# A change to a kernel

A Trainium2 kernel in raw Bass. Each change is traced through the code before it is run; then its result is given, and at the end why.

## The inputs

From the reference program:

~~~python
D_MODEL = 1024
BATCH = 1
SEQ = 256
DEPTH = 2
N_MEM = 256
HEAD_DIM = 64
MIX_WIDTH = D_MODEL
MEM_HEADS = 4
MEM_WIDTH = MEM_HEADS * HEAD_DIM
MAIN_WIDTH = MIX_WIDTH - MEM_WIDTH
SB_HEADS = MAIN_WIDTH // HEAD_DIM
CONV_WIDTH = 3
D_FF = -(-8 * D_MODEL // (3 * 256)) * 256
N_A_LAYERS = DEPTH // 2
N_B_LAYERS = DEPTH - N_A_LAYERS
BLOCK_Q = 128
EPS = 1e-6
DEPTH_2 = 1
GRID_W = 64
CTX_LEN = 256
N_MOD = 6
SGU_WIDTH = 1024
SGU_CHUNK = 128
SGU_GROUPS = 8
SGU_GROUP_DIM = SGU_WIDTH // SGU_GROUPS
GLA_HEADS = 4
GLA_KEY_DIM = D_MODEL // 2
GLA_VAL_DIM = D_MODEL
GLA_HEAD_K = GLA_KEY_DIM // GLA_HEADS
GLA_HEAD_V = GLA_VAL_DIM // GLA_HEADS
GLA_RANK = 16
GLA_GATE_NORMALIZER = 16.0
GLA_CHUNK = 64
D_FF_2 = 2816
CONV_K = 3
IN_SPLITS = (SGU_WIDTH, SGU_WIDTH, GLA_KEY_DIM, GLA_VAL_DIM, D_MODEL, D_MODEL, GLA_KEY_DIM, GLA_VAL_DIM, 2 * GLA_RANK)
D_IN = sum(IN_SPLITS)
OFF_KVG = sum(IN_SPLITS[:6])
_drawn_inputs = setup_inputs
def setup_inputs(seed=0):
    out = dict(first_inputs(seed))
    for name, value in second_inputs(seed + 1).items():
        if name != "x":
            out[name + "_2"] = value
    return out
def setup_inputs(seed=0):
    import zlib
    import numpy as np
    out = dict(_drawn_inputs(seed))
    spreads = {}
    factors = {'kv_norm': 17.176,
     'ffn_norm': 3.302,
     'mem_norm': 8.0,
     'final_norm': 2.761,
     'ctx_2': 3.027,
     'c_ctx_2': 4.365,
     'b_ada_2': 5.273,
     'sgu_ln_g_2': 26.73,
     'sgu_ln_b_2': 200.0,
     'sgu_b_2': 13.506,
     'gla_w2_2': 3.039,
     'gla_b2_2': 8.0,
     'gla_norm_g_2': 15.176,
     'ffn_conv_b_2': 64.0,
     'norm2_g_2': 5.302}
    for name, (base, spread) in spreads.items():
        noise = np.random.default_rng([zlib.crc32(name.encode()), seed]).standard_normal(out[name].shape)
        drawn = base * np.exp(spread * noise) if base else spread * noise
        out[name] = __import__('jax').numpy.asarray(drawn.astype(out[name].dtype))
    for name, factor in factors.items():
        out[name] = (out[name] * factor).astype(out[name].dtype)
    return out
~~~

## The kernel

This version passes the check below. Parts that the changes do not touch are left out, as marked.

~~~python
from contextlib import ExitStack, contextmanager
import numpy as np
import concourse.bass as bass
from concourse import mybir
P = 128
D = 1024
KC = D // P
T = 256
TT = T // P
FF = 2816
FC = FF // P
HD = 64
MAIN = 768
MC = MAIN // P
SBH = MAIN // HD
MEMH = 4
NMOD = 48
GH = 4
GCH = 64
GN = T // GCH
ROWS, COLS = 4, 64
RANK = 16
EPS = 1e-6
RING = 4
RAW = 6
# ... lines 26 to 28 left out
ACT = mybir.ActivationFunctionType
ALU = mybir.AluOpType
AX = mybir.AxisListType.X
EN = mybir.EngineType
ENGINES = [EN.PE, EN.Activation, EN.DVE, EN.Pool, EN.SP]
FFN_SLOTS = 3 * FC
N_SLOTS = (2 * (2 + 2) + 20 + KC + FFN_SLOTS + 12 + KC + KC + FFN_SLOTS + NMOD + 13
           + 8 + 8 + 1 + 4 + 4 + 8 + 8 + 8 + 8 + 3 * KC + FFN_SLOTS)
VEC_PARTS = [("mem_norm", 8), ("mix0", 8), ("mix1", 8), ("kv", 8), ("ffn0", 8), ("ffn1", 8), ("final", 8),
             ("norm1", 8), ("norm2", 8), ("final2", 8), ("conv", 3 * MC), ("b_ada", NMOD),
             ("gla_b2", 2 * GH), ("gla_g", 8), ("fconv", 9 * FC), ("fconv_b", FC), ("c", 16)]
VEC_AT, VEC_N = {}, 0
# ... lines 41 to 43 left out
class Mark:
    def __init__(self, counter, n, loop):
        self.counter, self.n, self.loop = counter, n, loop
    def value(self):
        if self.loop is None:
            return self.n
        per = self.loop.per.get(self.counter, 0)
        if self.loop.open:
            return self.n + self.loop.i * per
        return self.n + (self.loop.count - 1) * per
class Counter:
    def __init__(self, sem):
        self.sem, self.n, self.loop = sem, 0, None
    def after(self, instruction):
        instruction.then_inc(self.sem, 1)
        self.n += 1
        return Mark(self, self.n, self.loop)
    def last(self):
        return Mark(self, self.n, self.loop)
class Loop:
    def __init__(self, i, count, per):
        self.i, self.count, self.per, self.open = i, count, per, True
def wait(engine, *marks):
    for m in marks:
        if m is not None:
            engine.wait_ge(m.counter.sem, m.value())
def build(nc, stream, vec, xT, memT, ctxT, sq_consts, masks, scan_mask, sgu_bc, sgu_wT, gla_w2, out):
    pe, act, dve, pool, sp = nc.tensor, nc.scalar, nc.vector, nc.gpsimd, nc.sync
    with ExitStack() as ctx:
        def sb(name, shape, dt=F32):
            return ctx.enter_context(nc.sbuf_tensor(name, shape, dt))
        def sem(name):
            return ctx.enter_context(nc.semaphore(name))
# ... lines 77 to 79 left out
        X = sb("X", [P, KC, T])
        H = (sb("H_hi", [P, KC, T], F32R), sb("H_lo", [P, KC, T], F32R))
        Y = (sb("Y_hi", [P, KC, T], F32R), sb("Y_lo", [P, KC, T], F32R))
        SQ = sb("SQ", [P, KC, T])
        RS = sb("RS", [P, 2, T])
        G = (sb("G_hi", [P, T], F32R), sb("G_lo", [P, T], F32R))
        GF = sb("GF", [P, 2, T])
# ... lines 87 to 89 left out
        V = sb("V", [P, VEC_N])
        MOD = sb("MOD", [P, NMOD, 2])
        GS = sb("GS", [P, 3, KC])
        CW = sb("CW", [P, KC, P], F32R)
        ROWS4 = sb("ROWS4", [4, 512])
        EPS_COL = sb("EPS_COL", [P, 1])[:]
        CSF = sb("CSF", [P, KC, 2])
        small = sb("small", [P, 64])
        W2 = sb("W2", [P, 512])
        LR = sb("LR", [P, T])
        ARENA = sb("ARENA", [P, 24832])
        def area(at, *shape):
            n = int(np.prod(shape))
            assert at + n <= 24832
            v = ARENA[:, at:at + n]
            if len(shape) == 1:
                return v
            names = "abc"[:len(shape)]
            return v.rearrange(f"p ({' '.join(names)}) -> p {' '.join(names)}",
                               **{names[i]: shape[i] for i in range(1, len(shape))})
        PS = ctx.enter_context(nc.psum_tensor("PS", [P, 8, 512], F32))
# ... lines 111 to 114 left out
        hi, lo, used = Counter(sem("split_hi")), Counter(sem("split_lo")), Counter(sem("slot_used"))
        cP, cA, cD, cG = (Counter(sem(f"{e}_steps")) for e in ("pe", "act", "dve", "pool"))
        fetched = Counter(None)
        counters = [fetched, hi, lo, used, cP, cA, cD, cG]
        @contextmanager
        def loop(count, slots, act_steps, dve_steps, pool_steps=0):
            per = {fetched: slots, hi: slots, lo: slots, used: slots, cA: act_steps, cD: dve_steps,
                   cG: pool_steps}
            assert slots % RING == 0 and slots % RAW == 0
            start = [c.n for c in counters]
            with nc.Fori(0, count, engines=ENGINES) as i:
                this = Loop(i, count, per)
                for c in counters:
                    c.loop = this
                yield i
            this.open = False
            for c, n in zip(counters, start):
                c.loop = None
                assert c.n - n == per.get(c, 0), (c.sem, c.n - n, per.get(c, 0))
                c.n = n + count * per.get(c, 0)
        def load():
            n = fetched.n
            fetched.n += 1
            if n >= N_SLOTS:
                return
            this = lo.loop
            step = 0 if this is None else this.i * this.per[lo]
            if n >= RAW:
                sp.wait_ge(lo.sem, step + (n - RAW + 1))
            sp.dma_start(raw[n % RAW][:], stream[n] if this is None else
                         stream[bass.ds(step + n, 1)].rearrange("a p n -> (a p) n")).then_inc(loaded[n % RAW], 16)
        def refill():
            load()
            n = hi.n
            if n >= N_SLOTS:
                return
            r, q, this = n % RING, n % RAW, hi.loop
            step = 0 if this is None else this.i * this.per[hi]
            act.wait_ge(loaded[q], (0 if this is None else this.i * (16 * this.per[hi] // RAW))
                        + 16 * (n // RAW + 1))
            if n >= RING:
                act.wait_ge(used.sem, step + (n - RING + 1))
            m = hi.after(act.activation(w_hi[r][:], raw[q][:], ACT.Copy))
            wait(dve, m)
            lo.after(dve.tensor_tensor(w_lo[r][:], raw[q][:], w_hi[r][:], ALU.subtract))
        def slot():
            n = used.n
            pe.wait_ge(lo.sem, n + 1 + (0 if used.loop is None else used.loop.i * used.loop.per[used]))
            return n % RING
        free = {b: [] for b in range(8)}
        def claim(*banks):
            for b in banks:
                wait(pe, *free[b])
                free[b] = []
        def emptied(banks, *marks):
            for b in banks:
                free[b] = list(marks)
        def mm3(o, wh, wl, xh, xl, start, stop):
            pe.matmul(o, wh, xh, start=start, stop=False, skip_group_check=True)
            pe.matmul(o, wh, xl, start=False, stop=False, skip_group_check=True)
            return pe.matmul(o, wl, xh, start=False, stop=stop, skip_group_check=True)
        def mm(o, w, x, start=True, stop=True):
            return pe.matmul(o, w, x, start=start, stop=stop, skip_group_check=True)
        def tall_slot(o, h, ready=()):
            r = slot()
            for k in range(KC):
                if ready:
                    wait(pe, ready[k])
                w = slice(k * P, (k + 1) * P)
                last = mm3(o, w_hi[r][:, w], w_lo[r][:, w], h[0][:, k], h[1][:, k], k == 0, k == KC - 1)
            return used.after(last)
        def wide_slot(outs, h, width, part):
            r = slot()
            per = D // width
            for kk in range(per):
                k = part * per + kk
                w = slice(kk * width, (kk + 1) * width)
                for t, o in enumerate(outs):
                    tk = slice(t * P, (t + 1) * P)
                    mm(o, h[0][:, k, tk], w_hi[r][:, w], k == 0, False)
                    mm(o, h[1][:, k, tk], w_hi[r][:, w], False, False)
                    last = mm(o, h[0][:, k, tk], w_lo[r][:, w], False, k == KC - 1)
            return used.after(last)
        def gain(name, c):
            at = VEC_AT[name] + c
            return V[:, at:at + 1]
        def fence(*engines):
            for e in engines:
                wait(e, cA.last(), cD.last(), cG.last())
        def run(tasks):
            while tasks:
                try:
                    next(tasks[0])
                    return
                except StopIteration:
                    tasks.pop(0)
        def finish(tasks):
            while tasks:
                run(tasks)
        def project(count, h, evac, bg=None, ready=(), bg_steps=1, then=None):
            def one(i, straight):
                b = used.n % RING
# ... lines 217 to 239 left out
        def project_tokens(width, h, dst, banks, bg=None, bg_steps=1):
            claim(*banks)
            for part in range(KC * width // D):
                m = wide_slot([PS[:, b, 0:width] for b in banks], h, width, part)
                if part == KC * width // D - 1:
                    wait(act, m)
                    m = cA.after(act.activation(dst, PS[:, banks[0]:banks[1] + 1, 0:width], ACT.Copy))
                    emptied(banks, m)
                refill()
                for _ in range(bg_steps):
                    run(bg)
            return m
        def at_chunk(buf, i):
            if type(i) is int:
                return buf[:, i]
            return buf[:, bass.ds(i, 1)].rearrange("p a t -> p (a t)")
        def copy_out(buf, before=None):
            def evac(i, o, m):
                wait(act, m, before)
                return [cA.after(act.activation(at_chunk(buf, i), o, ACT.Copy))]
            evac.steps = (1, 0)
            return evac
        def split(src, dst, ready, shift=None, low=None):
            wait(act, ready)
            if shift is None:
                a = cA.after(act.activation(dst[0], src, ACT.Copy))
                if low is not None:
                    wait(pool, a, ready)
                    return cG.after(pool.tensor_tensor(dst[1], src, dst[0], ALU.subtract))
                wait(dve, a, ready)
                return cD.after(dve.tensor_tensor(dst[1], src, dst[0], ALU.subtract))
            a = cA.after(act.activation(dst[0], src, ACT.Identity, bias=shift))
            wait(dve, a, ready)
            return cD.after(dve.scalar_tensor_tensor(dst[1], src, shift, dst[0], ALU.add, ALU.subtract))
        def power(dst, src, scale, m):
            wait(act, m)
            m = cA.after(act.activation(dst, src, ACT.Ln, bias=EPS_COL, scale=scale))
            wait(act, m)
            return cA.after(act.activation(dst, dst, ACT.Exp, scale=-0.5))
        def squares(src, ready, at=SQ):
            marks = []
            for c in range(0, KC, 2):
                wait(act, *(ready[c:c + 2] if type(ready) is list else [ready]))
                m = cA.after(act.activation(at[:, c:c + 2], src[:, c:c + 2], ACT.Square))
                marks += [m, m]
            return marks
        def sum_squares(marks, b=4, at=SQ):
            claim(b)
            for k in range(KC):
                wait(pe, marks[k])
                last = mm(PS[:, b, 0:T], ONES, at[:, k], k == 0, k == KC - 1)
            return cP.after(last)
        def inverse_rms(m, dst, b=4):
            m = power(dst, PS[:, b, 0:T], 1.0 / D, m)
            emptied([b], m)
            return m
        def apply_norm(src, g, rs, m_rs, dst, shift=None, via=SQ):
            wait(dve, m_rs)
            marks, outs = [], []
            for c in range(KC + 1):
                if c < KC:
                    marks.append(cD.after(dve.scalar_tensor_tensor(via[:, c], src[:, c], g(c), rs,
                                                                   ALU.mult, ALU.mult)))
                if c:
                    k = c - 1
                    outs.append(split(via[:, k], (dst[0][:, k], dst[1][:, k]), marks[k], shift and shift(k),
                                      low="pool" if shift is None and k % 2 else None))
                yield
            return outs
        def whole(task, refills=0):
            left = KC + 1 - refills
            while True:
                left -= 1
                if refills and -refills <= left < 0:
                    refill()
                try:
                    next(task)
                except StopIteration as e:
                    return e.value
        def silu_set():
            act.preload_act_table(ACT.Silu)
        def exp_set():
            act.preload_act_table_set("natural_log_exp_and_others")
        MEM = area(0, KC, T)
# ... lines 324 to 327 left out
        for dst, src in ((mask_sb[:], masks), (scan_m[:], scan_mask), (W2[0:RANK, :], gla_w2[0]),
                         (W2[32:32 + RANK, :], gla_w2[1])):
            pool.dma_start(dst, src).then_inc(s_second, 16)
            n_second += 16
        IDENT, ONES, TRI = (consts[:, k * P:(k + 1) * P] for k in range(3))
        SEL = consts[0:4, 3 * P:]
# ... lines 334 to 349 left out
        sp.dma_start(X[:], xT).then_inc(s_x, 16)
        def modulation(g, rows=2, cols=3, held=False, bg=None):
            claim(rows)
            wait(pe, m_cw)
            for part in range(4):
# ... lines 355 to 363 left out
                if part < 3:
                    run(bg)
            def turn():
                wait(act, m, *mod_read[-1:])
                a = cA.after(act.activation(ROWS4[0:4, :], PS[0:4, rows, :], ACT.Copy))
# ... lines 369 to 385 left out
        KM = [area(19712 + 512 * l, 2, T) for l in range(2)]
        VM = [area(20736 + 512 * l, TT, 256) for l in range(2)]
# ... lines 388 to 390 left out
        dve.wait_ge(s_mem, 16)
        pool.wait_ge(s_mem, 16)
        mem_ready = apply_norm(MEM, lambda c: gain("mem_norm", c), RS[:, 0], m_rs, Y)
        mem_ready = whole(mem_ready)
        turn = modulation(1, rows=2, cols=3)
        next(turn)
        def first_norm():
            nonlocal h_ready
            wait(act, cD.last(), cG.last())
            act.wait_ge(s_x, 16)
            dve.wait_ge(s_x, 16)
            sq = squares(X, None)
            yield
            s = sum_squares(sq, 5)
            yield
            m_rs = inverse_rms(s, RS[:, 1], 5)
            yield
            h_ready = yield from apply_norm(X, lambda c: gain("mix0", c), RS[:, 1], m_rs, H)
        h_ready = None
        bg = [first_norm()]
# ... lines 411 to 415 left out
        finish(bg)
        def memory_attention(q, l, EX, PT, ready, bs, os, dst):
            wait(pe, ready)
            claim(*bs)
            for h in range(MEMH):
# ... lines 421 to 476 left out
        y_ready = [None] * KC
        def down(ready, first=False, final=False):
            r = slot()
            wait(pe, ready)
            for c in range(KC):
                w = slice(c * P, (c + 1) * P)
                last = mm3(PS[:, 4 + c // 2, (c % 2) * T:(c % 2 + 1) * T], w_hi[r][:, w], w_lo[r][:, w],
                           G[0][:], G[1][:], first and c % 2 == 0, final)
            return used.after(last)
        def hidden(d, after_down=None):
            wait(act, after_down)
            split(GF[:, 1], (G[0][:], G[1][:]), d)
        JB = 4
        def ffn(pair, ready, steps, last_loops=0, bg=None, tail=None):
            claim(0, 1, 2, 3)
            before = cD.last()
            hidden(pair(0, 0, before, ready))
            run(bg)
            claim(4, 5, 6, 7)
            before = cD.last()
            hidden(pair(1, 1, before, ()), down(before, first=True))
            refill()
            run(bg)
            loops = (FC - 2) // JB - last_loops
            with loop(loops, 3 * JB, JB * steps[0], JB * steps[1], JB * steps[2]) as i:
                for k in range(JB):
                    before = cD.last()
                    hidden(pair(i * JB + (2 + k), k % 2, before, ()), down(before))
                    refill()
            for j in range(2 + JB * loops, FC):
                before = cD.last()
                hidden(pair(j, j % 2, before, ()), down(before))
                refill()
                for _ in range(3):
                    run(tail)
            m = down(cD.last(), final=True)
            emptied(range(4), cA.last(), cD.last())
            refill()
            return m
        def swiglu_pair(j, parity, before, ready):
            gb, ub = 2 * parity, 2 * parity + 1
            m = tall_slot(PS[:, gb, 0:T], H, ready)
            wait(act, m, before)
            a = cA.after(act.activation(GF[:, 0], PS[:, gb, 0:T], ACT.Silu))
            refill()
            m = tall_slot(PS[:, ub, 0:T], H)
            wait(dve, m, a, before)
            d = cD.after(dve.tensor_tensor(GF[:, 1], PS[:, ub, 0:T], GF[:, 0], ALU.mult))
            refill()
            return d
        def add_down(m, scale=None):
            marks = []
            wait(dve, m)
            for c in range(0, KC, 2):
                b = 4 + c // 2
                if scale is None:
                    d = cD.after(dve.tensor_tensor(X[:, c:c + 2], PS[:, b].rearrange("p (a t) -> p a t", a=2),
                                                   X[:, c:c + 2], ALU.add))
                    marks += [d, d]
                else:
                    for k in (c, c + 1):
                        d = cD.after(dve.scalar_tensor_tensor(X[:, k], PS[:, b, (k % 2) * T:(k % 2 + 1) * T],
                                                              scale(k), X[:, k], ALU.mult, ALU.add))
                        marks.append(d)
                emptied([b], d)
            return marks
        class Residual:
            def __init__(self, scale=None):
                self.scale = scale
            def __call__(self, i, o, m):
                wait(dve, m)
                if self.scale is None:
                    d = cD.after(dve.tensor_tensor(X[:, i], o, X[:, i], ALU.add))
                else:
                    d = cD.after(dve.scalar_tensor_tensor(X[:, i], o, self.scale(i), X[:, i],
                                                          ALU.mult, ALU.add))
                self.added = d
                return [d]
            def square(self, i):
                wait(act, self.added)
                a = cA.after(act.activation(SQ[:, i], X[:, i], ACT.Square))
                wait(pool, a)
                if i:
                    wait(pool, self.sum)
                    a = cG.after(pool.tensor_tensor(SQ[:, 0], SQ[:, 0], SQ[:, i], ALU.add))
                self.sum = a
        def output_projection(y, ready, scale=None, bg=()):
            fence(act)
            res = Residual(scale)
            bg = list(bg)
            project(KC, y, res, bg, ready, then=res.square, bg_steps=1)
            finish(bg)
            claim(4)
            wait(pe, res.sum)
            return cP.after(mm(PS[:, 4, 0:T], ONES, SQ[:, 0]))
        QP = area(0, 2, T)
        CG = area(1024, MC, T)
        CU = area(5120, MC, T + 2)
        CV = area(6784, MC, T)
        m_pad = cD.after(dve.memset(CU[:, :, 0:2], 0.0))
        conv_ready = [None] * MC
        def tap3(t, c):
            at = VEC_AT["conv"] + t * MC + c
            return V[:, at:at + 1]
        def conv_input(i, o, m):
            wait(dve, m, c_ready[i])
            d = cD.after(dve.tensor_tensor(CU[:, i, 2:T + 2], o, CG[:, i], ALU.mult))
            cu_ready.append(d)
            return [d]
        def conv_taps(i):
            d = cu_ready[i]
            wait(act, d, m_pad)
            a = cA.after(act.activation(CV[:, i], CU[:, i, 0:T], ACT.Copy, scale=tap3(0, i)))
            wait(dve, a, d)
            for t in (1, 2):
                d = cD.after(dve.scalar_tensor_tensor(CV[:, i], CU[:, i, t:t + T], tap3(t, i), CV[:, i],
                                                      ALU.mult, ALU.add))
                if t == 1:
                    wait(dve, d)
            conv_ready[i] = d
        c_ready, cu_ready, gated = [], [], []
        def keep_c(i, o, m):
            wait(act, m)
            c_ready.append(cA.after(act.activation(CG[:, i], o, ACT.Copy)))
            return [c_ready[-1]]
        def gate_b(i, o, m):
            wait(dve, m, conv_ready[i])
            gated.append(cD.after(dve.tensor_tensor(CV[:, i], o, CV[:, i], ALU.mult)))
            return [gated[i]]
        def gated_split(i):
            y_ready[i] = split(CV[:, i], (Y[0][:, i], Y[1][:, i]), gated[i])
        fence(act)
        project(2, H, copy_out(QP), None, h_ready)
        bg = [memory_attention(QP, 0, area(8448, 8, T), area(10496, 4, 512), cA.last(),
                               (4, 5, 6, 7), (4, 5), Y)]
        project(MC, H, keep_c, bg)
        project(MC, H, conv_input, bg, then=conv_taps)
        project(MC, H, gate_b, bg, then=gated_split)
# ... lines 615 to 617 left out
        turn = modulation(2, rows=6, cols=7, held=True)
        ready = whole(apply_norm(X, lambda c: gain("ffn0", c), RS[:, 0], m_rs, H), 4)
# ... lines 620 to 623 left out
        KS = area(21760, MC, T)
        VS = area(23296, TT, MAIN)
        QB1 = area(0, KC, T)
        NB = 3 * P
        HG = 2
        NG = SBH // HG
        IN_FLIGHT = 3
        ZS = area(2048, IN_FLIGHT * HG, NB)
        LN = area(4352, IN_FLIGHT * HG, NB)
        AM = area(6656, SBH, NB)
        FMASK = area(11264, P)
        causal = mask_sb[:, 0]
        fence(pool)
        pool.wait_ge(s_second, n_second)
        m_am = cG.after(pool.memset(AM.bitcast(U32), 0))
        m_fm = cG.after(pool.tensor_copy(FMASK, causal))
        x_ready = add_down(m)
        sq = squares(X, x_ready)
        turn = modulation(3)
# ... lines 643 to 645 left out
        turn = modulation(4, rows=6, cols=7, held=True)
        h_ready = whole(apply_norm(X, lambda c: gain("mix1", c), RS[:, 0], m_rs, H), 4)
        next(turn)
        def kv_norm():
            nonlocal kv_ready
            fence(dve)
            kv_ready = yield from apply_norm(X, lambda c: gain("kv", c), RS[:, 0], m_rs, Y)
        fence(act)
        CTX, CSQ = area(15488, KC, T), area(17536, KC, T)
# ... lines 655 to 657 left out
        bg = [kv_norm()]
# ... lines 659 to 662 left out
        project(MC, H, copy_out(QB1), bg, bg_steps=2)
        m_q = cA.last()
        def in_flight(g):
            g = g % IN_FLIGHT
            return slice(g * HG, (g + 1) * HG)
# ... lines 668 to 764 left out
        def keep_k(i, o, m):
            wait(act, m)
            k_marks.append(cA.after(act.activation(KS[:, i], o, ACT.Copy)))
            return [k_marks[-1]]
# ... lines 769 to 771 left out
        project(MC, Y, keep_k, bg, kv_ready, bg_steps=2)
# ... lines 773 to 776 left out
        bg = [stick_output()]
        finish(bg)
        SH1, SC1, G1, SH2, SC2, G2 = (lambda c, b=0, k=k: MOD[:, 8 * k + c, b:b + 1] for k in range(6))
        def scaled_gain(i, k, b, name):
            at = VEC_AT[name]
            return cD.after(dve.scalar_tensor_tensor(GS[:, i], MOD[:, 8 * k:8 * k + 8, b], 1.0,
                                                     V[:, at:at + 8], ALU.add, ALU.mult))
# ... lines 784 to 801 left out
        def context_norm():
            nonlocal ctx_ready
            m_rs = m_ctx
            ctx_ready = yield from apply_norm(CTX, lambda c: GS[:, 0, c:c + 1], RS[:, 1], m_rs, Y,
                                              lambda c: SH1(c, 1), CSQ)
        m_ctx = ctx_ready = None
        fence(act)
        BC = area(20736, 3, D)
        WS = area(23808, KC, P)
# ... lines 811 to 814 left out
        turn = modulation(5, rows=6, cols=7, held=True)
        ready = whole(apply_norm(X, lambda c: gain("ffn1", c), RS[:, 0], m_rs, H), 4)
# ... lines 817 to 820 left out
        UB, VSB = area(0, KC, T), area(2048, TT, D)
        RB, GA = area(4096, KC, T), area(6144, KC, T)
        GB = area(8192, KC, T)
        KB, QB, VB = area(10240, GH, T), area(11264, GH, T), area(12288, TT, D)
        QD = area(14336, 2, GH, T)
        KI, KD = area(0, 2, GH, T), area(2048, 2, GH, T)
        CKI, CKD = area(6144, 2, GH, T), area(8192, 2, GH, T)
        ST = [area(at, 2 * GH, 256) for at in (16384, 18432, 0, 10240)]
        SC = KD
        LA = SQ[:].rearrange("p (d h) t -> p d h t", d=2)
        KDT = SQ[:].rearrange("p c (a t) -> p (c a) t", a=2)
        def lr_out(i, o, m):
            wait(act, m)
            return [cA.after(act.activation(LR[:], o, ACT.Copy))]
        def values(h, bg, steps=1):
            project_tokens(512, h, VB[:, :, 0:512], (0, 1), bg, steps)
            return project_tokens(512, h, VB[:, :, 512:1024], (2, 3), bg, steps)
# ... lines 838 to 849 left out
                marks.append(cD.after(dve.scalar_tensor_tensor(X[:, c], X[:, c], gain("final", c), RS[:, 0],
                                                               ALU.mult, ALU.mult)))
# ... lines 852 to 860 left out
        bg = [block1_end()]
        run(bg)
        project(1, Y, lr_out, bg, bg_steps=2)
        m_lr = cA.last()
        project(GH, Y, copy_out(KB), bg, bg_steps=2)
# ... lines 866 to 956 left out
        bg = [context_states()]
# ... lines 958 to 962 left out
        def spatial_gating():
# ... lines 964 to 997 left out
            for c in range(KC):
# ... lines 999 to 1012 left out
                for k in range(2):
                    m = cD.after(dve.tensor_tensor(
                        v4[:, k], PS[:, b, k * T:(k + 1) * T].rearrange("p (t q) -> p t q", t=TT),
                        bs[:, k].unsqueeze(1).to_broadcast([P, TT, P]), ALU.add))
                emptied([b], m)
                wait(dve, m)
# ... lines 1019 to 1022 left out
        bg = [spatial_gating()]
# ... lines 1024 to 1031 left out
        DEC = small[:, 32:64].rearrange("p (d h n) -> p d h n", d=2, h=GH)
        def linear_attention():
            fence(act)
            fence(dve)
            pool.wait_ge(s_second, n_second)
            m = yield from log_decays(KI, m_lr)
            for d in range(2):
                wait(dve, m)
                for hh in range(GH):
                    src, dst = KI[:, d, hh], LA[:, d, hh]
                    if d:
                        src, dst = src[:, ::-1], dst[:, ::-1]
                    m_la = cD.after(dve.tensor_tensor_scan(dst, scan_m[:], src, 0.0, ALU.mult, ALU.add))
                yield
            kds = []
            for d in range(2):
                e = 0 if d else GCH - 1
                b4 = LA[:, d].rearrange("p h (n t) -> p (h n) t", n=GN)
                k4 = KD[:, d].rearrange("p h (n t) -> p (h n) t", n=GN)
# ... lines 1051 to 1054 left out
                cA.after(act.activation(DEC[:, d].rearrange("p h n -> p (h n)"), b4[:, :, e], ACT.Exp,
                                        scale=1.0 / 16))
                kds.append(cA.after(act.activation(KD[:, d], KD[:, d], ACT.Exp, scale=1.0 / 16)))
                yield
            exps = []
            for d in range(2):
                cA.after(act.activation(QD[:, d], LA[:, d], ACT.Exp, scale=1.0 / 16))
                exps.append(cA.after(act.activation(KI[:, d], LA[:, d], ACT.Exp, scale=-1.0 / 16)))
                wait(dve, kds[d], m_kb)
                m_kd = cD.after(dve.tensor_tensor(KD[:, d], KD[:, d], KB, ALU.mult))
# ... lines 1065 to 1075 left out
            SCF = SC.rearrange("p d h (t c) -> p d (h t) c", t=TT)
            for d in range(2):
                bs = (4 + 2 * d, 5 + 2 * d)
                claim(*bs)
                for i in range(8):
                    tk = slice(i % 2 * P, (i % 2 + 1) * P)
# ... lines 1082 to 1090 left out
            wait(dve, m_sc)
            m_sc = cD.after(dve.tensor_tensor(SC[:, 0], SC[:, 0], SC[:, 1], ALU.add))
            wait(pe, m_t)
            wait(dve, cA.last())
            for n in range(GN - 1):
                m_st = None
                for i in range(2 * GH):
                    hh, d = i % GH, i // GH
                    b = 4 + i // 2
                    if i % 2 == 0:
                        claim(b)
                    cn = n if d == 0 else GN - 1 - n
                    t, o = cn // 2, GCH * (cn % 2)
                    last = mm(PS[:, b, (i % 2) * 256:(i % 2 + 1) * 256], KDT[o:o + GCH, i * TT + t],
                              VB[o:o + GCH, t, hh * 256:(hh + 1) * 256], i % 2 == 0, True)
                    if i % 2 == 0:
                        continue
                    m = cP.after(last)
                    wait(dve, m, states[n])
                    for k in (i - 1, i):
                        hh = k % GH
                        m_st = cD.after(dve.scalar_tensor_tensor(
                            ST[n + 1][:, k], ST[n][:, k], DEC[:, d, hh, cn:cn + 1],
                            PS[:, b, (k % 2) * 256:(k % 2 + 1) * 256], ALU.mult, ALU.add))
                    emptied([b], m_st)
                    if i % 4 == 3:
                        yield
                states.append(m_st)
            for hh in range(GH):
                b = 4 + hh
                claim(b)
                wait(pe, m_sc, *states[1:])
                for vc in range(2):
                    v = slice(hh * 256 + vc * P, hh * 256 + (vc + 1) * P)
                    for t in range(TT):
                        mm(PS[:, b, vc * T + t * P:vc * T + (t + 1) * P], VB[:, t, v],
                           SC[:, 0, hh, t * P:(t + 1) * P], vc == 0 and t == 0, False)
                    for d in range(2):
                        for n in range(GN):
                            cn = n if d == 0 else GN - 1 - n
                            last = mm(PS[:, b, vc * T + cn * GCH:vc * T + (cn + 1) * GCH],
                                      ST[n][:, d * GH + hh, vc * P:(vc + 1) * P],
                                      QD[:, d, hh, cn * GCH:(cn + 1) * GCH], False, True)
                m_o = cP.after(last)
                yield
# ... lines 1136 to 1142 left out
            for hh in range(GH):
                b = head_bank
                if hh % 2 == 0:
                    claim(b)
                wait(pe, msq)
                for vc in range(2):
                    last = mm(PS[:, b, (hh % 2) * T:(hh % 2 + 1) * T], ONES, SQ[:, 2 * hh + vc],
                              vc == 0, vc == 1)
                if hh % 2:
# ... lines 1152 to 1154 left out
                    yield
            wait(pool, m, silu_r[0])
            rg = []
            for hh in range(GH):
                two = slice(2 * hh, 2 * hh + 2)
                rg.append(cG.after(pool.tensor_tensor(RB[:, two], RB[:, two],
                                                      RS4[:, hh:hh + 1].to_broadcast([P, 2, T]), ALU.mult)))
            for hh in range(GH):
# ... lines 1163 to 1172 left out
        def ob_split(hh):
            two = slice(2 * hh, 2 * hh + 2)
            m = split(SQ[:, two], (H[0][:, two], H[1][:, two]), obs[hh])
            ob_ready.extend([m, m])
        states, obs, ob_ready, silu_r, head_bank = [None], [], [], [], 3
        def branch_a(i, o, m):
            wait(dve, m, sg)
            return [cD.after(dve.tensor_tensor(GA[:, i], o, GA[:, i], ALU.mult))]
        bg = [linear_attention()]
# ... lines 1182 to 1185 left out
        m = cA.after(act.activation(GB, RB, ACT.Sigmoid))
        exp_set()
        wait(dve, m)
        for c in range(KC):
            m = cD.after(dve.scalar_tensor_tensor(RB[:, c], RB[:, c], gain("gla_g", c), GB[:, c],
                                                  ALU.mult, ALU.mult))
        silu_r.append(m)
        wait(act, m)
        project(KC, H, copy_out(GB), bg)
        m_gb = cA.last()
        for g in (6, 7, 8, 9):
            turn = modulation(g, bg=bg)
            run(bg)
            whole(turn)
        project(KC, Y, branch_a, bg, y_ready)
        m_a = cD.last()
        finish(bg)
        turn = modulation(10)
        next(turn)
        wait(act, m_gb)
        sgb = cA.after(act.activation(GB, GB, ACT.Sigmoid))
        exp_set()
        whole(turn)
        wait(dve, cD.last())
        scaled_gain(2, 4, 0, "norm2")
        m_gs = cD.last()
        def branch_b(i, o, m):
            wait(dve, m, sgb)
            d = cD.after(dve.tensor_tensor(GB[:, i], o, GB[:, i], ALU.mult))
            wait(dve, d, m_a)
            e = cD.after(dve.tensor_tensor(GB[:, i], GA[:, i], GB[:, i], ALU.add))
            merged.append(e)
            return [d]
        def merged_split(i):
            y_ready[i] = split(GB[:, i], (Y[0][:, i], Y[1][:, i]), merged[i])
        merged = []
        project(KC, H, branch_b, [], ob_ready, then=merged_split)
        s = output_projection(Y, y_ready, scale=lambda c: G1(c))
        wait(dve, m_gs)
        wait(act, m_gs)
        m_rs = inverse_rms(s, RS[:, 0])
        turn = modulation(11, rows=6, cols=7, held=True)
        ready = whole(apply_norm(X, lambda c: GS[:, 2, c:c + 1], RS[:, 0], m_rs, H, lambda c: SH2(c)), 4)
        next(turn)
        IMG = area(0, ROWS + 2, COLS + 2)
        ACC = area(512, 2, ROWS, COLS)
        fence(dve)
        cD.after(dve.memset(IMG, 0.0))
        act.preload_act_table(ACT.Gelu)
        def column(name, j):
            at = VEC_AT[name]
            return V[:, at + j:at + j + 1] if type(j) is int else V[:, bass.ds(j + at, 1)]
        def tap(t, j):
            return column("fconv", j + t * FC)
        def conv_pair(j, parity, before, ready):
            gb, vb = 2 * parity, 2 * parity + 1
            m = tall_slot(PS[:, gb, 0:T], H, ready)
            wait(act, m, before)
            img = PS[:, gb, 0:T].rearrange("p (r c) -> p r c", r=ROWS)
            a0 = cA.after(act.activation(IMG[:, 1:ROWS + 1, 1:COLS + 1], img, ACT.Copy))
            a1 = cA.after(act.activation(ACC[:, 0], img, ACT.Identity, bias=column("fconv_b", j),
                                         scale=tap(4, j)))
            refill()
            wait(act, a0)
            a2 = cA.after(act.activation(ACC[:, 1], IMG[:, 0:ROWS, 0:COLS], ACT.Copy, scale=tap(0, j)))
            wait(dve, a0, a1)
            d = [a1, a2]
            for n, t in enumerate((1, 2, 3, 5, 6, 7, 8)):
                r0, c0 = t // 3, t % 3
                k = n % 2
                wait(dve, d[k])
                d[k] = cD.after(dve.scalar_tensor_tensor(ACC[:, k], IMG[:, r0:r0 + ROWS, c0:c0 + COLS],
                                                         tap(t, j), ACC[:, k], ALU.mult, ALU.add))
            wait(pool, *d)
            g = cG.after(pool.tensor_tensor(ACC[:, 0], ACC[:, 0], ACC[:, 1], ALU.add))
            m = tall_slot(PS[:, vb, 0:T], H)
            refill()
            wait(act, g)
            a = cA.after(act.activation(GF[:, 0], ACC[:, 0].rearrange("p r c -> p (r c)"), ACT.Gelu))
            wait(dve, m, a)
            return cD.after(dve.tensor_tensor(GF[:, 1], PS[:, vb, 0:T], GF[:, 0], ALU.mult))
        m = ffn(conv_pair, ready, (5, 9, 1), last_loops=1, bg=[turn])
        exp_set()
        x_ready = add_down(m, scale=lambda c: G2(c))
        assert used.n == hi.n == N_SLOTS, (used.n, hi.n, N_SLOTS)
        s = sum_squares(squares(X, x_ready))
        m_rs = inverse_rms(s, RS[:, 0])
        wait(dve, m_rs)
        OUT = area(0, KC, T)
        for c in range(KC):
            m = cD.after(dve.scalar_tensor_tensor(OUT[:, c], X[:, c], gain("final2", c), RS[:, 0],
                                                  ALU.mult, ALU.mult))
            if c % 4 == 3:
                wait(sp, m)
                sp.dma_start(out[:, c - 3:c + 1], OUT[:, c - 3:c + 1]).then_inc(s_out, 16)
        sp.wait_ge(s_out, 2 * 16)
def _tall(w, first, count):
    return w[:, first * P:(first + count) * P].reshape(KC, P, count, P).transpose(2, 1, 0, 3).reshape(count, P, D)
def _wide(w, first, width):
    per = D // width
    return w[:, first:first + width].reshape(KC // per, per, P, width).transpose(0, 2, 1, 3) \
        .reshape(KC // per, P, D)
def _ffn(gate, up, down):
    g, u, d = _tall(gate, 0, FC), _tall(up, 0, FC), down.reshape(FC, P, D)
    parts = [g[0:1], u[0:1]]
    for j in range(1, FC):
        parts += [g[j:j + 1], u[j:j + 1], d[j - 1:j]]
    return parts + [d[FC - 1:]]
def _fm(a):
    return np.ascontiguousarray(a.T.reshape(-1, P, a.shape[0]).transpose(1, 0, 2))
def _cols(v):
    v = v.reshape(-1, v.shape[-1])
    return v.reshape(v.shape[0], -1, P).transpose(2, 0, 1).reshape(P, -1)
def layout(i):
    w_ada = i["w_ada_2"][0]
    ada = [_wide(w_ada, g * 512, 512) for g in range(NMOD // 4)]
    a_in, w_in, kv, b_in = i["a_in"][0], i["w_in_2"][0], i["w_kv_shared"], i["b_in"][0]
    at = np.cumsum([0, 8, 8, 4, 8, 8, 8, 4, 8])
    u, vs, q, r, ga, gb, k, v, lr_at = (int(a) for a in at)
    wlr = np.zeros((D, P), np.float32)
    wlr[:, 0:RANK] = w_in[:, lr_at * P:lr_at * P + RANK]
    wlr[:, 32:32 + RANK] = w_in[:, lr_at * P + RANK:lr_at * P + 2 * RANK]
    lr = _tall(wlr, 0, 1)
    mkv = i["w_mem_kv"]
    values = [_wide(w_in, v * P, 512), _wide(w_in, v * P + 512, 512)]
    up = i["ffn_w_up_2"][0]
    parts = [ada[0], ada[1]]
    for l in range(2):
        parts += [_tall(mkv[l], 0, 2), _wide(mkv[l], 256, 256)]
    parts += [_tall(a_in, 18, 2), _tall(a_in, 6, 12), _tall(a_in, 0, 6), _tall(i["w_o"][0], 0, KC), ada[2]]
    parts += _ffn(i["w_gate"][0], i["w_up"][0], i["w_down"][0])
    parts += [ada[3], ada[4], _tall(b_in, MC, 2), _tall(b_in, 0, MC), _tall(kv, 0, MC), _wide(kv, MAIN, 512),
              _wide(kv, MAIN + 512, 256), _tall(i["w_o"][1], 0, KC), ada[5]]
    parts += _ffn(i["w_gate"][1], i["w_up"][1], i["w_down"][1])
    parts += [lr, _tall(w_in, k, 4)] + values
    parts += [_tall(w_in, u, 8), _wide(w_in, vs * P, 512), _wide(w_in, vs * P + 512, 512)]
    parts += [lr, _tall(w_in, k, 4), _tall(w_in, q, 4)] + values
    parts += [_tall(w_in, r, 24), *ada[6:10], _tall(i["w_br_a_2"][0], 0, KC), ada[10]]
    parts += [_tall(i[n][0], 0, KC) for n in ("w_br_b_2", "w_o_2")]
    parts += [ada[11]]
    parts += _ffn(up[:, :FF], up[:, FF:], i["ffn_w_down_2"][0])
    stream = np.concatenate(parts)
    assert stream.shape == (N_SLOTS, P, D), stream.shape
    c2 = np.stack([i["c_2"][0], i["c_ctx_2"]])
    vec = {
        "mem_norm": _cols(i["mem_norm"]), "mix0": _cols(i["mix_norm"][0]), "mix1": _cols(i["mix_norm"][1]),
        "kv": _cols(i["kv_norm"]), "ffn0": _cols(i["ffn_norm"][0]), "ffn1": _cols(i["ffn_norm"][1]),
        "final": _cols(i["final_norm"]), "norm1": _cols(i["norm1_g_2"]), "norm2": _cols(i["norm2_g_2"]),
        "final2": _cols(i["final_norm_g_2"]), "conv": _cols(i["conv_w"][0]), "b_ada": _cols(i["b_ada_2"]),
        "gla_b2": _cols(i["gla_b2_2"][0]), "gla_g": _cols(i["gla_norm_g_2"]),
        "fconv": _cols(i["ffn_conv_w_2"][0].reshape(9, FF)), "fconv_b": _cols(i["ffn_conv_b_2"]),
        "c": c2.reshape(2, KC, P).transpose(2, 1, 0).reshape(P, 16),
    }
    vec = np.ascontiguousarray(np.concatenate([vec[n] for n, _ in VEC_PARTS], axis=1))
    a, b = np.arange(P)[:, None], np.arange(P)[None, :]
    consts = np.concatenate([a == b, a + b >= 0, a >= b, a % 2 == b[:, :2]], axis=1).astype(np.float32)
    same = a // GCH == b // GCH
    masks = np.stack([a < b, same & (a <= b), same & (a >= b)], axis=1).astype(np.uint32)
    scan = np.broadcast_to((np.arange(T) % GCH != 0).astype(np.float32), (P, T)).copy()
    bc = np.stack([i["sgu_ln_g_2"][0], i["sgu_ln_b_2"][0], i["sgu_b_2"][0].reshape(D)])
    w2 = i["gla_w2_2"][0]
    return {
        "stream": stream, "vec": vec, "xT": _fm(i["x"][0]), "memT": _fm(i["mem"][0]), "ctxT": _fm(i["ctx_2"][0]),
        "sq_consts": consts, "masks": masks, "scan_mask": scan,
        "sgu_bc": np.ascontiguousarray(np.broadcast_to(bc, (P, 3, D))),
        "sgu_wT": np.ascontiguousarray(i["sgu_w_2"][0].transpose(2, 0, 1)),
        "gla_w2": np.ascontiguousarray(w2),
    }
def kernel(**inputs):
    import concourse.bacc as bacc
    from concourse.bass_utils import run_bass_kernel_spmd
    arrays = layout({k: np.asarray(v) for k, v in inputs.items()})
    nc = bacc.Bacc("TRN2", target_bir_lowering=False, num_devices=1, dynamic_dma_scratch_size=1024)
    args = [nc.dram_tensor(k, a.shape, mybir.dt.from_np(a.dtype), kind="ExternalInput").ap()
            for k, a in arrays.items()]
    out = nc.dram_tensor("outT", (P, KC, T), F32, kind="ExternalOutput").ap()
    build(nc, *args, out)
    r = run_bass_kernel_spmd(nc, [arrays], core_ids=[0])
    got = r.results[0]["outT"]
    return np.ascontiguousarray(got.transpose(2, 1, 0).reshape(1, T, D))
~~~

## The check

Each version is built for the chip and then run in the instruction-level simulator with its race detector on. The run must end, and the outputs must be finite and agree with the reference within bounds. A version can fail by a data race, a semaphore race, a deadlock, NaN or inf, wrong values, a read of memory that it has not written, or a refusal by the build. The simulator fills memory that was never written with NaN and refuses most reads of bytes that still belong to an earlier tile.

## Change 1, to the kernel above

~~~diff
--- before.py
+++ after.py
@@ -1228,7 +1228,7 @@
         ready = whole(apply_norm(X, lambda c: GS[:, 2, c:c + 1], RS[:, 0], m_rs, H, lambda c: SH2(c)), 4)
         next(turn)
         IMG = area(0, ROWS + 2, COLS + 2)
-        ACC = area(512, 2, ROWS, COLS)
+        ACC = area(512, 4, ROWS, COLS)
         fence(dve)
         cD.after(dve.memset(IMG, 0.0))
         act.preload_act_table(ACT.Gelu)
@@ -1237,34 +1237,68 @@
             return V[:, at + j:at + j + 1] if type(j) is int else V[:, bass.ds(j + at, 1)]
         def tap(t, j):
             return column("fconv", j + t * FC)
-        def conv_pair(j, parity, before, ready):
-            gb, vb = 2 * parity, 2 * parity + 1
-            m = tall_slot(PS[:, gb, 0:T], H, ready)
-            wait(act, m, before)
-            img = PS[:, gb, 0:T].rearrange("p (r c) -> p r c", r=ROWS)
+        def conv_gate(j, parity, ready=()):
+            b = 2 * parity
+            m = tall_slot(PS[:, b, 0:T], H, ready)
+            wait(act, m, cD.last(), cA.last())
+            img = PS[:, b, 0:T].rearrange("p (r c) -> p r c", r=ROWS)
             a0 = cA.after(act.activation(IMG[:, 1:ROWS + 1, 1:COLS + 1], img, ACT.Copy))
-            a1 = cA.after(act.activation(ACC[:, 0], img, ACT.Identity, bias=column("fconv_b", j),
+            a1 = cA.after(act.activation(ACC[:, b], img, ACT.Identity, bias=column("fconv_b", j),
                                          scale=tap(4, j)))
-            refill()
             wait(act, a0)
-            a2 = cA.after(act.activation(ACC[:, 1], IMG[:, 0:ROWS, 0:COLS], ACT.Copy, scale=tap(0, j)))
-            wait(dve, a0, a1)
-            d = [a1, a2]
+            a2 = cA.after(act.activation(ACC[:, b + 1], IMG[:, 0:ROWS, 0:COLS], ACT.Copy, scale=tap(0, j)))
+            return a1, a2
+        def conv_taps(j, parity, firsts):
+            b = 2 * parity
+            d = list(firsts)
             for n, t in enumerate((1, 2, 3, 5, 6, 7, 8)):
                 r0, c0 = t // 3, t % 3
                 k = n % 2
                 wait(dve, d[k])
-                d[k] = cD.after(dve.scalar_tensor_tensor(ACC[:, k], IMG[:, r0:r0 + ROWS, c0:c0 + COLS],
-                                                         tap(t, j), ACC[:, k], ALU.mult, ALU.add))
+                d[k] = cD.after(dve.scalar_tensor_tensor(ACC[:, b + k], IMG[:, r0:r0 + ROWS, c0:c0 + COLS],
+                                                         tap(t, j), ACC[:, b + k], ALU.mult, ALU.add))
             wait(pool, *d)
-            g = cG.after(pool.tensor_tensor(ACC[:, 0], ACC[:, 0], ACC[:, 1], ALU.add))
-            m = tall_slot(PS[:, vb, 0:T], H)
+            cG.after(pool.tensor_tensor(ACC[:, b], ACC[:, b], ACC[:, b + 1], ALU.add))
+        def conv_value(parity, m_up, m_acc, before):
+            b = 2 * parity
+            wait(act, m_acc, before)
+            a = cA.after(act.activation(GF[:, 0], ACC[:, b].rearrange("p r c -> p (r c)"), ACT.Gelu))
+            wait(dve, a, m_up, before)
+            return cD.after(dve.tensor_tensor(GF[:, 1], PS[:, b + 1, 0:T], GF[:, 0], ALU.mult))
+        def conv_block(j, parity, ready=(), value=True, after=True, first=False):
+            before, m_up, m_acc = cD.last(), used.last(), cG.last()
+            firsts = conv_gate(j, parity, ready)
+            d = conv_value(1 - parity, m_up, m_acc, before) if value else None
             refill()
-            wait(act, g)
-            a = cA.after(act.activation(GF[:, 0], ACC[:, 0].rearrange("p r c -> p (r c)"), ACT.Gelu))
-            wait(dve, m, a)
-            return cD.after(dve.tensor_tensor(GF[:, 1], PS[:, vb, 0:T], GF[:, 0], ALU.mult))
-        m = ffn(conv_pair, ready, (5, 9, 1), last_loops=1, bg=[turn])
+            conv_taps(j, parity, firsts)
+            wait(pe, before)
+            tall_slot(PS[:, 2 * parity + 1, 0:T], H)
+            refill()
+            m = down(before, first=first) if after else None
+            if value:
+                hidden(d, m)
+            if after:
+                refill()
+        claim(0, 1, 2, 3)
+        conv_block(0, 0, ready, value=False, after=False)
+        run([turn])
+        claim(4, 5, 6, 7)
+        conv_block(1, 1, after=False)
+        conv_block(2, 0, first=True)
+        conv_block(3, 1)
+        loops = (FC - 4) // JB
+        with loop(loops, 3 * JB, 5 * JB, 9 * JB, JB) as i:
+            for k in range(JB):
+                conv_block(i * JB + (4 + k), k % 2)
+        for j in range(4 + JB * loops, FC):
+            conv_block(j, j % 2)
+        before, m_up, m_acc = cD.last(), used.last(), cG.last()
+        d = conv_value((FC - 1) % 2, m_up, m_acc, before)
+        m = down(before)
+        refill()
+        hidden(d, m)
+        m = down(cD.last(), final=True)
+        refill()
         exp_set()
         x_ready = add_down(m, scale=lambda c: G2(c))
         assert used.n == hi.n == N_SLOTS, (used.n, hi.n, N_SLOTS)
@@ -1291,6 +1325,12 @@
     for j in range(1, FC):
         parts += [g[j:j + 1], u[j:j + 1], d[j - 1:j]]
     return parts + [d[FC - 1:]]
+def _conv_ffn(gate, up, down):
+    g, u, d = _tall(gate, 0, FC), _tall(up, 0, FC), down.reshape(FC, P, D)
+    parts = [g[0:1], u[0:1], g[1:2], u[1:2]]
+    for j in range(2, FC):
+        parts += [g[j:j + 1], u[j:j + 1], d[j - 2:j - 1]]
+    return parts + [d[FC - 2:]]
 def _fm(a):
     return np.ascontiguousarray(a.T.reshape(-1, P, a.shape[0]).transpose(1, 0, 2))
 def _cols(v):
@@ -1323,7 +1363,7 @@
     parts += [_tall(w_in, r, 24), *ada[6:10], _tall(i["w_br_a_2"][0], 0, KC), ada[10]]
     parts += [_tall(i[n][0], 0, KC) for n in ("w_br_b_2", "w_o_2")]
     parts += [ada[11]]
-    parts += _ffn(up[:, :FF], up[:, FF:], i["ffn_w_down_2"][0])
+    parts += _conv_ffn(up[:, :FF], up[:, FF:], i["ffn_w_down_2"][0])
     stream = np.concatenate(parts)
     assert stream.shape == (N_SLOTS, P, D), stream.shape
     c2 = np.stack([i["c_2"][0], i["c_ctx_2"]])
~~~

### Trace

1. The hunks, in order.
- `ACC` grows from 2 to 4 images: ARENA 512..1536 instead of 512..1024.
- `conv_pair` becomes `conv_gate`, `conv_taps`, `conv_value` and `conv_block`. They touch IMG, ACC, GF, G, PSUM banks 0..7, and the counters cA, cD, cG, used, hi, lo and fetched.
- The call of `ffn` becomes explicit blocks 0..3, a loop of `(FC - 4) // JB` trips, blocks 20 and 21, and two closing `down` calls.
- `run([turn])` is called once, and `emptied(range(4), ...)` is gone.
- `_conv_ffn` reorders the last 66 stream slots, and `layout` uses it.

2. Stream order. FC = 22. The consumer takes g0,u0,g1,u1, then g,u,d(j-2) for j = 2..21, then d20,d21. `_conv_ffn` emits g0,u0,g1,u1, then g[j],u[j],d[j-2], then d[20:]. The total is 4 + 60 + 2 = 66 = 3·FC, so `FFN_SLOTS` holds. For the data, block j's `conv_value(1 - parity, ...)` makes value j-1, and its `down(before)` comes ahead of `hidden(d, m)`, so it reads G of value j-2. These match.

3. Loop budget per block. Act has a0, a1, a2, Gelu and the split copy, 5 in all. DVE has seven taps, the product and the subtract, 9. Pool has 1. There are 3 slots and 3 refills. `loop(loops, 3 * JB, 5 * JB, 9 * JB, JB)` agrees, and 12 divides by both RING and RAW. Marks are taken at each block's start, so k=0 of trip 1 waits for the start value plus one trip, which is the end of trip 0. These counts close.

4. Could IMG be overwritten while taps read it? `wait(act, m, cD.last(), cA.last())` precedes a0. The cD mark covers the previous block's last DVE step and all its taps. In block 0 it covers the memset. The first tap waits only for a1, but a0 precedes a1 on ScalarE's strict FIFO and both increment cA. Tap 2 waits for a2.

5. ACC reuse. Block j writes images b and b+1, last used by block j-2. Pool's sum of j-2 is waited for in block j-1 by `wait(act, m_acc, before)`. The Gelu that reads it is covered by `cA.last()` in block j. The added range 1024..1536 lies inside the old ST[2] and KI, as 512..1024 did. The memset after `fence(dve)` and the act wait on cD follow the earlier compute. That reuse is ordered.

6. GF and G. Gelu writes GF[:,0] after `before`, which includes the earlier product. The product writes GF[:,1] after Gelu, which sits behind the previous split copy on act, and after the previous subtract through `before`. `hidden(d, m)` waits for the down that reads G. In block 1 m is None, and no conv down has read G yet. `down(before)` in block 2 waits for block 1's subtract, so both halves of G are ready.

7. PSUM banks. Gate j writes bank 2p, read by a0/a1 of j-2. Block j-1's `wait(pe, before)` includes j-2's final DVE work, behind those reads. For block 2, block 1's `before` covers block 0's seventh tap, which follows a1. Up j writes 2p+1 after `wait(pe, before)`, whose count includes the product that read up j-2. The product concurrent with up j reads the other parity's bank. After the end only banks 4..7 are used, so the lost `emptied` for 0..3 costs nothing. `claim(4, 5, 6, 7)` still comes after the first resumption of `turn`. Whether the dropped second resumption held work is in left-out lines of `turn`, and is not guessed.

8. Can the ring lock? In a block, act waits for used after the gate, after up and after down. PE's up and down wait only for the earlier `before` and for slots already refilled. No cycle appears. Redefining `conv_taps` is harmless, since the earlier project had received the old function.

9. The end of the stream inside the loop. Let F be the first FFN slot, so N_SLOTS = F+66. Blocks 0,1 use 4 and blocks 2,3 use 6, so the loop starts at used = F+10. Four trips of 12 end at F+58. Refill runs RING = 4 ahead, since the four slots of modulation(11) are repaid by `whole(..., 4)`. Thus hi ends at F+62, within N_SLOTS.

10. Does the raw fetch also stay inside? `refill` calls `load()` first, with `n = fetched.n`. The guard `if n >= N_SLOTS: return` tests the first-trip number only, while the address is `stream[bass.ds(step + n, 1)]`. If fetched leads hi by L, the last trip's last load has index F+61+L. The limit is F+65, so L must be at most 4.

11. What is L? The wait `sp.wait_ge(lo.sem, step + (n - RAW + 1))` lets six raw buffers be ahead. A startup filling all six and then calling refill, which loads one more each time, keeps L = 6. Filling five keeps L = 5. The startup lines are left out, so L is not proved. With L = 6 the last trip reads F+66 and F+67, and with L = 5 it reads F+66; all are past the array.

12. Comparison with the old schedule. It began its loop at used = F+5 and ended at F+53. Hi ended at F+57, and with L = 6 the highest fetch was F+62, legal. The new loop keeps four trips but starts five slots later. A margin of three slots at L = 6 becomes an overrun of two. After the loop the Python count exceeds N_SLOTS and `load` returns, so the issue is confined to trip 3. The surplus slots would never be converted, so values would survive if the access itself were permitted.

13. Weighing. Dataflow, banks, counts and stream order close on printed waits. The one open place is the fetch guard that ignores `step`. Any prefetch lead of five or six makes the loop's last loads step beyond the stream tensor, and six raw buffers suggest such a lead. The forecast is an out-of-bounds DRAM access in the final trip, with real uncertainty because the prefill is unseen. Should the lead be at most four, the version would be expected to pass.

Verdict before the run: it reads memory that it has not written, or goes out of bounds (chance of passing: 42 in 100).

### Result

The version passed the check.

## Why change 1 passed

A near version failed with a data race:

~~~text
PsumBankConflict: PSUM bank conflict (core 0): PE WRITE(PS) and the earlier DVE READ(PS) both use PSUM bank 1, partitions 0-31, and nothing orders them: the earlier instruction is DVE instruction #883 and engine PE is only synchronized with DVE instructions through #882.
Prior Instruction I-10580 : DVE TensorTensor wait:S[dve_steps]>=538 out=[dt.float32@GF_set+256:[[512, 128], [1, 256]]] in=[dt.float32@PS_set+512:[[4096, 128], [1, 256]], dt.float32@GF_set:[[512, 128], [1, 256]]] op=AluOpType.mult  update:S[dve_steps]++1
[cut]
~~~

From that version to this one:

~~~diff
--- before.py
+++ after.py
@@ -1272,4 +1272,5 @@
             refill()
             conv_taps(j, parity, firsts)
+            wait(pe, before)
             tall_slot(PS[:, 2 * parity + 1, 0:T], H)
             refill()
~~~

The easiest break is PSUM bank `2 * parity + 1`. Block j's up projection writes it, while the product that reads up j-2 is issued only one block earlier, in `conv_value(1 - parity, ...)`. The line that protects it is `wait(pe, before)`, placed ahead of `tall_slot(PS[:, 2 * parity + 1, 0:T], H)`. `before` is `cD.last()` at block start, so it counts that product and the subtract after it.

The near version lacks only this line. Its PE waits for `before` first inside `down(before)`, after the up matmuls. The message shows the result: a PE write and a DVE read of bank 1, the read being #883, a `mult` of `PS_set+512` with `GF_set` into `GF_set+256`. PE is synchronised only through #882. The slot wait on `lo` does not cover #883. The writer is not named, but is likely an even block's up projection, with block 2 the first candidate.

The rule comes from the message. The Trainium skill's PSUM page also says that TensorE writing and VectorE reading one bank and quadrant together raise a collision, which hardware does not arbitrate.

Step 7 closes this place. Stream order, loop counts and the reuse of `G`, `GF`, `IMG` and `ACC` also close.

The trace in hindsight. Step 13 went wrong: it rested the forecast on "six raw buffers suggest such a lead", although step 11 had said that L is not proved. The line `sp.wait_ge(lo.sem, step + (n - RAW + 1))` only caps how far fetching may run ahead; it does not set the lead. Step 9 likewise stated "RING = 4 ahead" without proof: the repaid slots of `modulation(11)` keep the lead as it was, while the wait on `used` only caps it, and its size depends on left-out lines.

The recount stands as conditional arithmetic. The loop ends at used = F+58, so its last load has index F+57 plus the two leads together, and the limit F+65 allows a total of 8. Nothing printed gives a total above 8, so no out-of-bounds access had been shown. The pass suggests that the total is at most 8, but no printed line confirms it. The guard in `load` does ignore `step`, as step 10 says.

Steps 2 to 8 already held a sound reason to lean towards a pass: the stream order, the counts and the printed waits closed. Step 12's remark that surplus slots would not be converted protects the values only, not an access past the array.

To carry over. When a rewrite delays a PSUM read by a block, check that PE waits for that read before the next write to the same bank, not merely before a later matmul. Treat a ring's wait as an upper bound on its lead, and do not forecast an overrun from that bound alone.
